# A change to a kernel

A Trainium2 kernel in raw Bass. Each change is traced through the code before it is run; then its result is given, and at the end why.

## The inputs

From the reference program:

~~~python
D_MODEL = 1024
BATCH = 1
SEQ = 256
DEPTH = 2
DEC_BATCH = 8
DEC_SEQ = 4
PAST_LEN = 1024
PAGE_SIZE = 128
HEAD_DIM = 64
ROT_DIM = HEAD_DIM // 4
ROPE_THETA = 500000.0
EPS = 1e-6
BLK = 128
NEG = -1e30
H_A = 8
Q_LORA = 384
KV_LORA = 256
NOPE_A = 64
ROPE_A = 32
V_A = 64
MLA_SCALE = (NOPE_A + ROPE_A) ** -0.5
H_B = 8
DIL_PATTERNS = ((128, 1), (512, 4), (2048, 16))
B_WINDOW = 2048
H_C = 16
KV_C = 4
C_WINDOW = 128
F_DENSE = 2816
N_EXPERTS = 8
TOP_K = 2
F_EXPERT = 3584
N_AB = (DEPTH + 1) // 2
N_C = DEPTH // 2
OFF_KV = Q_LORA
OFF_KR = Q_LORA + KV_LORA
OFF_B = Q_LORA + KV_LORA + ROPE_A
D_IN_AB = OFF_B + 3 * H_B * HEAD_DIM
D_CAT_AB = H_A * V_A + H_B * HEAD_DIM
D_QKV_C = (H_C + 2 * KV_C) * HEAD_DIM
kernel_name = 'hybrid_mla_dilated_swa_sink_moe_step'
F32 = jnp.float32
~~~

The reference program's inputs, by name, type and shape:

~~~text
x_prompt: float32 [1, 256, 1024]
x_sample: float32 [8, 4, 1024]
c_prompt: float32 [1, 1024]
c_sample: float32 [8, 1024]
cache_mla_ckv: float32 [1, 80, 128, 256]
cache_mla_krope: float32 [1, 80, 128, 32]
cache_b_k: float32 [1, 8, 1024, 8, 64]
cache_b_v: float32 [1, 8, 1024, 8, 64]
cache_c_k: float32 [1, 8, 128, 4, 64]
cache_c_v: float32 [1, 8, 128, 4, 64]
page_table: int32 [8, 8]
w_ada: float32 [2, 1024, 6144]
b_ada: float32 [2, 6144]
g_pre_mix: float32 [2, 1024]
g_post_mix: float32 [2, 1024]
g_pre_ffn: float32 [2, 1024]
g_post_ffn: float32 [2, 1024]
w_in_ab: float32 [1, 1024, 2208]
g_q_a: float32 [1, 384]
w_q_b: float32 [1, 384, 768]
g_kv_a: float32 [1, 256]
w_kv_b: float32 [1, 256, 8, 128]
w_out_ab: float32 [1, 1024, 1024]
w_ffd_in: float32 [1, 1024, 5632]
w_ffd_out: float32 [1, 2816, 1024]
w_qkv_c: float32 [1, 1024, 1536]
sinks_c: float32 [1, 16]
w_out_c: float32 [1, 1024, 1024]
w_router: float32 [1, 1024, 8]
b_router: float32 [1, 8]
w_moe_in: float32 [1, 8, 1024, 7168]
w_moe_out: float32 [1, 8, 3584, 1024]
~~~

## The kernel

This version passes the check below. Parts that the changes do not touch are left out, as marked.

~~~python
from contextlib import ExitStack
import numpy as np
import concourse.bass as bass
from concourse import mybir
F32 = mybir.dt.float32
I32 = mybir.dt.int32
U32 = mybir.dt.uint32
ALU = mybir.AluOpType
ACT = mybir.ActivationFunctionType
AX_X = mybir.AxisListType.X
D, P, KD = 1024, 128, 8
NTP, NB, TS = 256, 8, 4
NS = NB * TS
NT = NTP + NS
# ... lines 15 to 19 left out
FD, NE, FE = 2816, 8, 3584
NFD, NFE = FD // P, FE // P
# ... lines 22 to 24 left out
NA1 = 12
MLA_SCALE = float(NOPE + RA) ** -0.5
# ... lines 27 to 40 stand in the diff
C_EPS = C_CM + 128
NCST = C_EPS + 1
M_A, M_B, M_C, M_SB, M_NA, M_NB = 0, 384, 768, 1152, 1152 + BCOLS, 1152 + BCOLS + 256
NMSK = M_NB + 256
def shape_constants():
    f = np.float32
    c = np.zeros((P, NCST), f)
# ... lines 48 to 54 stand in the diff
    for half, at in ((RA // 2, C_RA), (HD // 8, C_RB)):
        inv = f(THETA) ** (-np.arange(half, dtype=f) / f(half))
        for t in range(3):
            ang = pos[t].astype(f)[:, None] * inv.astype(f)[None, :]
            cos, sin = np.cos(ang).astype(f), np.sin(ang).astype(f)
# ... lines 60 to 82 left out
def ring_plan():
    plan = [("ada0", j, 1) for j in range(12)]
# ... lines 85 to 103 left out
    at, arrived, total = {}, {}, [0] * NSLOT
    for n, (kind, j, dmas) in enumerate(plan):
        total[n % NSLOT] += 16 * dmas
        at[(kind, j)] = n
# ... lines 108 to 114 left out
def ada1_steps():
    u0 = units_of_layer0()
    at = [u for u in range(-1, len(u0) - 1) if u0[u + 1][0] in ("As", "Bs")]
    return {u: j for j, u in enumerate(at[:NA1])}
def units_of_layer1():
    out = []
    for i in range(8):
        out += [("Cs", i), ("Cp", 2 * i), ("Cp", 2 * i + 1)]
# ... lines 123 to 129 stand in the diff
    NU = len(units)
    rows_of = {"Ap": 128, "Bp": 128, "Cp": 128, "As": 32, "Bs": 32, "Cs": 64}
    ktiles_of = {"As": NPG, "Bs": 5, "Cs": 1}
    ctx = ExitStack()
    with ctx:
        def sb(name, shape, dt=F32):
# ... lines 136 to 143 stand in the diff
        o_or_q = sb("o_or_q", [P, KD * NT])
        rinv_rstd = sb("rinv_rstd", [P, 2 * NT])
        rinv, rstd = rinv_rstd[:, 0:NT], rinv_rstd[:, NT:2 * NT]
        mod = sb("mod", [P, 2, 48, 9])
        coef = sb("coef", [P, 4, KD, 9])
        cst = sb("cst", [P, NCST])
# ... lines 150 to 164 left out
        fT = work[:, 2304:4608].rearrange("p (k n) -> p k n", k=KD)
# ... lines 166 to 204 left out
                [gqkv[0:CB * NT_ADA, 0:WA], rinv_rstd[0:CB * NT_ADA, 0:WA]]]
        probsT = mixview(768).rearrange("p (b n) -> p b n", b=2)
# ... lines 207 to 224 stand in the diff
        topf = rt[:, 72:78].rearrange("p (t n) -> p t n", t=3)
        gate = rt[:, 84:96].rearrange("p (t n) -> p t n", t=3)
        oh = rt[:, 96:144].rearrange("p (w t n) -> p w t n", w=2, t=3)
        mask = rt[:, 144:168].rearrange("p (t n) -> p t n", t=3)
        gates = rt[:, 168:195].rearrange("p (n t) -> p n t", t=3)
        posm = rt[:, 195:222].rearrange("p (n t) -> p n t", t=3)
        cur = rt[:, 222:228].rearrange("p (w t) -> p w t", w=2)
        pm_t = rt[:, 232:256].rearrange("p (t n) -> p t n", t=3)
        cnt = rt[:, 256:264]
        passes = rt[:, 265:266]
        passes_i = rt[:, 267:268].bitcast(I32)
        silu_d = z[:, 22 * NT:23 * NT]
        ps = ctx.enter_context(nc.psum_tensor("ps", [P, 8 * 512], F32))
        def bank(i, n=512, at_=0, rows=P):
# ... lines 239 to 245 stand in the diff
        s_pt = sem("page_table_loaded")
        x_tp, x_cp = sem("x_transposed"), sem("x_copied")
        c_silu, c_tp, c_cp = sem("c_silu"), sem("c_transposed"), sem("c_copied")
        sq_done, sq_added, stat_done, std_done = sem("squares_done"), sem("squares_added"), sem("sums_done"), sem("std_done")
        h_part, h_done, x_upd = sem("h_before_shift"), sem("h_done"), sem("x_updated")
        ada_done, ada_row, ada_tp, ada_add = sem("ada_done"), sem("ada_rows_copied"), sem("ada_transposed"), sem("ada_added")
        z_done, z_cp, z_rdy = sem("z_done"), sem("z_copied"), sem("z_ready")
        t_done, t_cpA, t_cpV = (sem("mixer_transposes_done"), sem("mixer_transposes_copied_act"),
                               sem("mixer_transposes_copied_vec"))
        q_done, q_cp, q_rope = sem("q_done"), sem("q_copied"), sem("q_roped")
        qn_rdy = sem("qn_ready")
        bd_rdy = sem("block_diagonal_ready")
        kt_tp = [sem("cache_transposed_even"), sem("cache_transposed_odd")]
        kt_cp = [sem("cache_copied_even"), sem("cache_copied_odd")]
        sc_done, sc_cp, mx_done, ex_done, pr_done = (sem("scores_done"), sem("scores_copied"), sem("max_done"),
                                                     sem("exp_done"), sem("probs_done"))
        pt_tp, pt_cp, pv_done, pv_cp = (sem("probs_transposed"), sem("probsT_copied"), sem("pv_done"),
                                        sem("pv_copied"))
        ob_done, ob_cp = sem("b_rows_done"), sem("b_rows_copied")
        oa_done, oa_cp = sem("oa_done"), [sem("oa_copied_act"), sem("oa_copied_vec")]
        f_done, f_cp = sem("f_done"), sem("f_copied")
        gu_done, si_done, act_done = sem("gate_up_done"), sem("silu_done"), sem("act_done")
        y_tp, y_cp, s_out = sem("y_transposed"), sem("y_copied"), sem("stored")
        s_out0 = sem("stored_layer0")
        s_out1 = sem("stored_layer1")
        chain_v = sem("vector_chain")
# ... lines 272 to 280 stand in the diff
        chain_e = sem("vector_chain_experts")
        KT_BANKS = (7, 6, 2)
# ... lines 283 to 303 left out
        def t_copies(engine, copy, act, t0, t1):
            for t in range(t0, t1):
                if by_act(t) == act:
                    dst, r0, r1, n = t_dst[t]
                    engine.wait_ge(t_done, t + 1)
                    copy(dst, ps[r0:r1, 512 * (4 + t % 4):512 * (4 + t % 4) + n]).then_inc(t_cpA if act else t_cpV, 1)
# ... lines 310 to 325 left out
        for kind, j, _n in plan:
# ... lines 327 to 339 left out
        def _(sp):
# ... lines 341 to 361 left out
            def put(kind, j):
# ... lines 363 to 365 left out
                if kind == "in_ab":
                    c0, w = ((0, 384), (384, 288), (672, 512), (1184, 512), (1696, 512))[j]
# ... lines 368 to 375 left out
                elif kind in ("bk", "bv"):
                    src = t_in["cache_b_k" if kind == "bk" else "cache_b_v"][0, j].rearrange("s h d -> s (h d)")
# ... lines 378 to 380 left out
                elif kind == "mla":
                    ck, kr = t_in["cache_mla_ckv"][0], t_in["cache_mla_krope"][0]
                    with sp.Fori(0, NPG) as i:
                        page = sp.value_load(ptab[0:1, bass.ds(NPG * j + i, 1)], min_val=0, max_val=ck.shape[0] - 1)
                        sp.dma_start(ring[:, n % NSLOT, bass.ds(256 * i, 256)],
                                     ck[bass.ds(page, 1), :, :].rearrange("a s c -> (a s) c")).then_inc(s, 16)
                        sp.dma_start(ring[:, n % NSLOT, bass.ds(2048 + 64 + 96 * i, 32)],
                                     kr[bass.ds(page, 1), :, :].rearrange("a s c -> (a s) c")).then_inc(s, 16)
# ... lines 389 to 413 left out
            sp.wait_ge(s_pt, 16)
            for kind, j, _n in plan[12:]:
# ... lines 416 to 454 stand in the diff
            gp.dma_start(gqkv[:, 0:QL], t_in["g_q_a"].broadcast_to([P, QL])).then_inc(s_ld, 16)
            gp.dma_start(gqkv[:, QL:QL + KV], t_in["g_kv_a"].broadcast_to([P, KV])).then_inc(s_ld, 16)
            gp.dma_start(sinks[:, :], t_in["sinks_c"].broadcast_to([P, HC])).then_inc(s_ld, 16)
            gp.dma_start(brout[:, :], t_in["b_router"].broadcast_to([P, NE])).then_inc(s_ld, 16)
# ... lines 459 to 463 left out
            def store(dst, src, s):
                gp.dma_start(dst, src).then_inc(s, 16)
# ... lines 466 to 481 left out
            for kk in range(2):
                cols = slice(512 * kk, 512 * kk + 512)
                gp.wait_ge(y_cp, 3 * kk + 3)
# ... lines 485 to 491 left out
        def _(pe):
            mm, tp = nc.tensor.matmul, nc.tensor.transpose
# ... lines 494 to 852 left out
            for j in range(3):
                landed("qkv_c", j)
                wt = chunk("qkv_c", j, 0, 4096).rearrange("p (k m) -> p k m", k=KD)
                for t, (t0, n) in enumerate(TILES):
                    if nz >= 19:
                        pe.wait_ge(z_cp, nz - 3)
                    for k in range(KD):
                        if nz == 15:
                            pe.wait_ge(h_done, 16 + k + 1)
# ... lines 862 to 868 stand in the diff
            pe.wait_ge(z_rdy, 11)
            for k in range(2):
                tp_tiles(lambda t, n: z_c[0:n, t, 1024 + 128 * k:1152 + 128 * k], 128)
            copied(pe, nt - 1)
# ... lines 873 to 882 stand in the diff
                for k in range(KD):
                    if t == 0:
                        pe.wait_ge(h_done, 24 + k + 1)
                    last = mm(bank(0, 8, 8 * t, n), hT[:, k, t0:t0 + n], wrout[:, k, :], start=(k == 0), stop=(k == KD - 1))
# ... lines 887 to 896 left out
            for t in range(3):
                for tt in range(t + 1):
                    last = mm(bank(1, 8, 8 * t), cst[:, C_UP:C_UP + 128] if tt == t else ones, mask[:, tt, :],
                              start=(tt == 0), stop=(tt == t))
# ... lines 901 to 991 stand in the diff
            npass = pe.value_load(passes_i[0:1, :], min_val=1, max_val=MAXPASS)
            with pe.If(npass > 1):
                with pe.Fori(1, npass) as p_:
# ... lines 995 to 1001 stand in the diff
                pe.wait_ge(x_upd, 24 + 4 * kk + 4)
                for t, (t0, n) in enumerate(TILES):
                    for k in range(4):
                        last = tp(bank(3 * kk + t, 128, 128 * k, n), xT[:, 4 * kk + k, t0:t0 + n], ident)
                    last.then_inc(y_tp, 1)
        @block.scalar
        def _(act):
            def fn(out, in_, f, **kw):
                return nc.scalar.activation(out, in_, f, **kw)
            def fn_copy(out, in_):
                return fn(out, in_, ACT.Copy)
            def std(n):
                act.wait_ge(stat_done, n + 1)
                fn(rstd[:, :], bank(7, NT), ACT.Sqrt, scale=1.0 / D, bias=cst[:, C_EPS:C_EPS + 1]).then_inc(std_done, 1)
# ... lines 1016 to 1019 left out
            def f_out(L, n):
                for k in range(KD):
                    act.wait_ge(f_done, 8 * L + k + 1)
                    fn(sq[:, k, :], bank(4 + k % 2, NT), ACT.Square).then_inc(sq_done, 1)
                    fn(fT[:, k, :], bank(4 + k % 2, NT), ACT.Copy).then_inc(f_cp, 1)
# ... lines 1025 to 1031 left out
            fn(cstok, ctok, ACT.Silu).then_inc(c_silu, 1)
# ... lines 1033 to 1116 left out
            def unit_out(u):
# ... lines 1118 to 1132 left out
                elif kind == "Bs":
                    for r in range(2):
                        for j in range(4):
                            c0 = 512 * (3 + u % 2) + 32 * j + 4 * (2 * j + r)
                            last = fn(oT[64 * r:64 * r + 64, 4 + j, tok:tok + TS], ps[64 * r:64 * r + 64, c0:c0 + 4], ACT.Copy)
                else:
                    for r in range(2):
                        for j in range(2):
                            c0 = 512 * out_bank(u) + 64 * j + 16 * (2 * j + r)
# ... lines 1142 to 1182 left out
            for h in range(0, HA, 2):
                act.wait_ge(oa_done, h + 1)
                fn(oT[0:64, h // 2, :], ps[0:64, 512 * (h % 4):512 * (h % 4) + NT], ACT.Copy).then_inc(oa_cp[0], 1)
# ... lines 1186 to 1188 left out
            for f in range(NFD):
# ... lines 1190 to 1192 left out
                fn(silu_d, bank(2 * (f % 2), NT), ACT.Silu).then_inc(si_done, 1)
# ... lines 1194 to 1196 left out
            for j in range(3):
                for t, (t0, n) in enumerate(TILES):
                    act.wait_ge(z_done, nz + 1)
                    out, src = z_c[0:n, t, 512 * j:512 * j + 512], bank(nz % 4, 512, 0, n)
                    if j < 2:
                        out = out.rearrange("p (r a d) -> p a r d", a=2, r=4)
                        src = src.rearrange("p (a r d) -> p a r d", a=2, r=4)
                    fn(out, src, ACT.Copy).then_inc(z_cp, 1)
# ... lines 1205 to 1211 left out
            for t, (t0, n) in enumerate(TILES):
                for kk in range(2):
                    i = 2 * t + kk
                    act.wait_ge(htok_tp, i + 1)
                    fn(htok[t][0:n, 512 * kk:512 * kk + 512], bank(4 + i % 2, 512, 0, n), ACT.Copy).then_inc(htok_cp, 1)
            act.wait_ge(lg_cp, 1)
# ... lines 1218 to 1250 stand in the diff
            npass = act.value_load(passes_i[0:1, :], min_val=1, max_val=MAXPASS)
# ... lines 1252 to 1258 stand in the diff
            std(7)
            for i in range(6):
                kk, t = i // 3, i % 3
                n = TILES[t][1]
                act.wait_ge(y_tp, i + 1)
                fn(htok[t][0:n, 512 * kk:512 * kk + 512], bank(i, 512, 0, n), ACT.Copy).then_inc(y_cp, 1)
        @block.vector
        def _(dve):
# ... lines 1267 to 1276 left out
            def pre_norm(n, l, w):
# ... lines 1278 to 1286 left out
                V.tensor_tensor(sample(hT), sample(hT), per_batch(sh), ALU.add).then_inc(h_part, 1)
                for k in range(KD):
                    V.scalar_tensor_tensor(out=hT[:, k, 0:NTP], in0=xT[:, k, 0:NTP], scalar=coef[:, 2 * w, k, 0:1],
                                           in1=rinv[:, 0:NTP], op0=ALU.mult, op1=ALU.mult).then_inc(h_part, 1)
# ... lines 1291 to 1301 left out
            def post_norm(n, m, w):
# ... lines 1303 to 1316 left out
                base = nv[0]
# ... lines 1318 to 1328 left out
            def coefficients(l):
                for w in range(2):
                    for i, (name, blk) in enumerate((("pre", 8), ("post", 16))):
                        g = vecT[:, 96 + 32 * w + 16 * i + 8 * l:96 + 32 * w + 16 * i + 8 * l + 8].unsqueeze(2).broadcast_to([P, 8, 9])
                        src = mod[:, l, 24 * w + blk:24 * w + blk + 8, :]
# ... lines 1334 to 1429 left out
            def unit_max(u):
# ... lines 1431 to 1441 left out
                scale = MLA_SCALE if kind[0] == "A" else HD_SCALE
# ... lines 1443 to 1524 left out
            for h in range(1, HA, 2):
                dve.wait_ge(oa_done, h + 1)
                V.tensor_copy(oT[64:128, h // 2, :], ps[64:128, 512 * (h % 4):512 * (h % 4) + NT]).then_inc(oa_cp[1], 1)
            post_norm(1, 0, 0)
            pre_norm(2, 0, 1)
            for f in range(NFD):
                dve.wait_ge(si_done, f + 1)
                V.tensor_tensor(actd[:, f, :], bank(2 * (f % 2) + 1, NT), silu_d, ALU.mult).then_inc(act_done, 1)
# ... lines 1533 to 1555 left out
            V.memset(oh, 0.0)
            V.memset(gate, 0.0)
# ... lines 1558 to 1564 stand in the diff
                last = V.tensor_tensor(logit[0:n, t, :], bank(0, 8, 8 * t, n), brout[0:n, :], ALU.add)
            link(last)
            for t, (t0, n) in enumerate(TILES):
# ... lines 1568 to 1581 left out
            V.tensor_tensor(mask, oh[:, 0, :, :], oh[:, 1, :, :], ALU.add).then_inc(msk_done, 1)
# ... lines 1583 to 1603 left out
            ne = [0]
            def elink(ins, base):
                ne[0] += 1
                ins.then_inc(chain_e, 1)
                dve.wait_ge(chain_e, base + ne[0])
            def choose(e, gathered, turned, base):
                if gathered is not None:
                    dve.wait_ge(e_gat, gathered)
                    dve.wait_ge(e_ptp, turned)
                V.tensor_copy(cur[:, 0:1, :], posm[:, bass.ds(e, 1), :])
                elink(V.tensor_copy(cur[:, 1:2, :], gates[:, bass.ds(e, 1), :]), base)
                for t in range(3):
                    last = V.tensor_scalar(pick[:, t, :], iota_c, cur[:, 0, t:t + 1], None, ALU.is_equal)
# ... lines 1617 to 1644 stand in the diff
            pass_body(0, 0, 1)
            dve.wait_ge(pass_rdy, 1)
            npass = dve.value_load(passes_i[0:1, :], min_val=1, max_val=MAXPASS)
            with dve.If(npass > 1):
                with dve.Fori(1, npass) as p_:
                    dve.wait_ge(e_pick, 9 * p_)
                    ne[0] = 0
                    base = 10 * p_ - 1
# ... lines 1653 to 1659 stand in the diff
_INS = ["x_prompt", "x_sample", "c_prompt", "c_sample", "cache_mla_ckv", "cache_mla_krope", "cache_b_k", "cache_b_v",
        "cache_c_k", "cache_c_v", "page_table", "w_ada", "b_ada", "g_pre_mix", "g_post_mix", "g_pre_ffn", "g_post_ffn",
# ... lines 1662 to 1670 left out
def kernel(**inputs):
# ... lines 1672 to 1675 left out
    cst, msk = shape_constants()
    for name, a in [(n, inputs[n]) for n in _INS] + [("cst", cst), ("msk", msk)]:
        a = np.ascontiguousarray(a)
        arrays[f"in_{name}"] = a
        t_in[name] = nc.dram_tensor(f"in_{name}", a.shape, mybir.dt.from_np(a.dtype), kind="ExternalInput").ap()
# ... lines 1681 to 1685 left out
~~~

## The check

Each version is built for the chip and then run in the instruction-level simulator with its race detector on. The run must end, and the outputs must be finite and agree with the reference within bounds. A version can fail by a data race, a semaphore race, a deadlock, NaN or inf, wrong values, a read of memory that it has not written, or a refusal by the build. The simulator fills memory that was never written with NaN and refuses most reads of bytes that still belong to an earlier tile.

## Change 1, to the kernel above

~~~diff
--- before.py
+++ after.py
@@ -27,14 +27,18 @@
 HD_SCALE = float(HD) ** -0.5
 EPS, NEG = 1e-6, -1e30
 THETA = 500000.0
-CAP = 144
+NARROW, EXTRA = 64, 32
+CAP = P + EXTRA
 MAXPASS = -(-NT // CAP)
-CX = CAP - P
+PICK = CAP + 2 * P
+FCH = FE // 512
 SLOT = 4096
 NSLOT = 4
-OSLOT = 14 * 256
+NMSLOT = 7
+MIX = 14336
+TAIL = NMSLOT * SLOT
 BCOLS = 5 * 128
-C_ID, C_ONE, C_UP, C_IC, C_I8 = 0, 128, 256, 384, 384 + CAP
+C_ID, C_ONE, C_UP, C_IC, C_I8 = 0, 128, 256, 384, 384 + PICK
 C_RA = C_I8 + 8
 C_RB = C_RA + 3 * 64
 C_CM = C_RB + 3 * 32
@@ -48,7 +52,7 @@
     c[:, C_ID:C_ID + 128] = np.eye(P)
     c[:, C_ONE:C_ONE + 128] = 1
     c[:, C_UP:C_UP + 128] = np.triu(np.ones((P, P)), 1)
-    c[:, C_IC:C_IC + CAP] = np.arange(CAP)
+    c[:, C_IC:C_IC + PICK] = np.concatenate([np.arange(CAP), np.arange(P) % NARROW, P + np.arange(P) % EXTRA])
     c[:, C_I8:C_I8 + 8] = np.arange(8)
     c[:, C_EPS] = EPS
     pos = [np.arange(128), 128 + np.arange(128), PAST + np.arange(128) % TS]
@@ -123,7 +127,8 @@
     return out
 def build(nc, t_in, t_out):
     plan, at, arrived, ring_total = ring_plan()
-    NPLAN = len(plan)
+    def slot_at(kind, j):
+        return at[(kind, j)] % NSLOT
     ada1 = ada1_steps()
     units = units_of_layer0() + units_of_layer1()
     NU0 = len(units_of_layer0())
@@ -136,8 +141,9 @@
             return ctx.enter_context(nc.sbuf_tensor(name, shape, dt))
         def sem(name):
             return ctx.enter_context(nc.semaphore(name))
-        ring = sb("ring", [P, NSLOT, SLOT])
-        mix = sb("mix", [P, 4 * OSLOT])
+        big = sb("big", [P, NSLOT * SLOT + MIX])
+        ring = big[:, 0:NSLOT * SLOT].rearrange("p (s n) -> p s n", s=NSLOT)
+        mix = big[:, NSLOT * SLOT:NSLOT * SLOT + MIX]
         xT = sb("xT", [P, KD, NT])
         work = sb("work", [P, 3 * KD * NT])
         z = sb("z", [P, 6624])
@@ -207,18 +213,27 @@
         qbd = mixview(1024)
         qbd0 = qbd.rearrange("p (b j n) -> p b j n", b=NB, j=4)
         qbd1 = qbd.rearrange("p (b j n) -> p b j n", b=NB, j=2)
-        oring = mix[:, 0:4 * OSLOT].rearrange("p (s n) -> p s n", s=4)
-        acte = z[:, 0:28 * CAP].rearrange("p (f n) -> p f n", f=28)
-        hsel = z[:, 28 * CAP:36 * CAP].rearrange("p (k n) -> p k n", k=KD)
-        oeT = z[:, 36 * CAP:44 * CAP].rearrange("p (k n) -> p k n", k=KD)
-        sil = z[:, 44 * CAP:46 * CAP].rearrange("p (b n) -> p b n", b=2)
-        otok = [work[:, 0:D], work[0:CX, D:2 * D]]
+        slots = (slot_at("qkv_c", 2), slot_at("c_cache", 0), 4, 5, 6, slot_at("out_c", 0), slot_at("out_c", 1))
+        def wslot(c):
+            n = slots[c % NMSLOT]
+            return big[:, n * SLOT:n * SLOT + SLOT]
+        actT = [z[:, 0:FCH * 256].rearrange("p (j n) -> p j n", j=FCH),
+                z[:, FCH * 256:FCH * 512].rearrange("p (j n) -> p j n", j=FCH),
+                z[:, FCH * 512:FCH * 640].rearrange("p (j n) -> p j n", j=FCH)]
+        hsel = z[:, FCH * 640:FCH * 640 + KD * CAP].rearrange("p (k n) -> p k n", k=KD)
+        a_at = FCH * 640 + KD * CAP
+        a_tok = [z[:, a_at:a_at + 256], z[:, a_at + 256:a_at + 512], z[:, a_at + 512:a_at + 640]]
+        tail = big[:, TAIL:NSLOT * SLOT + MIX]
+        sil = [tail[:, 0:256], tail[:, 256:512], tail[:, 512:640]]
+        putT = [tail[:, 640:640 + NT], tail[:, 640 + NT:640 + 2 * NT]]
+        rt = tail[:, 640 + 2 * NT:2048]
+        otok = [work[:, 0:512], work[:, 512:1024], work[:, 1024:1280]]
         gpl = work[:, 2 * D:2 * D + 2]
         cnt_i = work[0:1, 2 * D + 8:2 * D + 16].bitcast(I32)
         htok = [work[:, 4608:4608 + D], work[:, 4608 + D:4608 + 2 * D], o_or_q[:, 0:D]]
-        pick = o_or_q[:, D:D + 3 * CAP].rearrange("p (t n) -> p t n", t=3)
-        putT = [o_or_q[:, D + 3 * CAP:D + 3 * CAP + NT], o_or_q[0:CX, D + 3 * CAP + NT:D + 3 * CAP + 2 * NT]]
-        rt = o_or_q[:, D + 3 * CAP + 2 * NT:2304]
+        pick = o_or_q[:, D:D + 3 * PICK].rearrange("p (t n) -> p t n", t=3)
+        E_BANK = ((0, 1, 2), (3, 1, 2))
+        G_BANK = (0, 1, 3)
         logit = rt[:, 0:24].rearrange("p (t n) -> p t n", t=3)
         top = rt[:, 24:48].rearrange("p (t n) -> p t n", t=3)
         topi = rt[:, 48:72].bitcast(U32).rearrange("p (t n) -> p t n", t=3)
@@ -239,7 +254,7 @@
             return ps[0:rows, 512 * i + at_:512 * i + at_ + n]
         ident = cst[:, C_ID:C_ID + 128]
         ones = cst[:, C_ONE:C_ONE + 128]
-        iota_c = cst[:, C_IC:C_IC + CAP]
+        iota_c = cst[:, C_IC:C_IC + PICK]
         s_in = [sem(f"ring_in{i}") for i in range(NSLOT)]
         s_ld, s_ldm = sem("loaded"), sem("loaded_vectors")
         s_xload = sem("x_loaded")
@@ -272,9 +287,10 @@
         htok_tp, htok_cp, lg_done, lg_cp = sem("htok_transposed"), sem("htok_copied"), sem("logits_done"), sem("logits_copied")
         ge_done, msk_done, pos_done, pass_rdy = sem("gate_exp_done"), sem("route_masks_done"), sem("positions_done"), sem("passes_ready")
         e_gu, e_si, e_act = sem("e_gate_up_done"), sem("e_silu_done"), sem("e_act_done")
-        e_in, e_used = [sem(f"oring_in{i}") for i in range(4)], sem("oring_used")
-        e_half, e_ocp = sem("e_out_first_half_done"), sem("e_out_copied")
-        e_tp, e_tcpA, e_tcpV = sem("e_out_transposed"), sem("e_out_tok_copied_act"), sem("e_out_tok_copied_vec")
+        e_in = [sem(f"expert_weights_in{i}") for i in range(NMSLOT)]
+        e_g, e_o = sem("e_gate_weights_used"), sem("e_out_weights_used")
+        e_t, e_tcA, e_tcV = sem("e_act_turned"), sem("e_act_turned_copied_act"), sem("e_act_turned_copied_vec")
+        e_ocA, e_ocV = sem("e_out_copied_act"), sem("e_out_copied_vec")
         e_cb, e_add = sem("combine_done"), sem("combine_added")
         e_pick, e_gat, e_gcpA, e_gcpV = sem("pick_ready"), sem("gathered"), sem("gather_copied_act"), sem("gather_copied_vec")
         e_ptp, e_pcp = sem("put_transposed"), sem("put_copied")
@@ -416,39 +432,39 @@
                 put(kind, j)
             wi = t_in["w_moe_in"][0].rearrange("e (k p) m -> p e k m", p=P)
             wo = t_in["w_moe_out"][0].rearrange("e (f p) m -> p e f m", p=P)
-            def expert_loads(it, i, half):
-                e = 2 * i + half
-                def put_in(j):
-                    c = 14 * half + j
-                    sl = (NPLAN + c) % NSLOT
-                    sp.wait_ge(e_gu, 56 * it + (2 * c + 2))
-                    for g in range(2):
-                        src = wi[:, bass.ds(e, 1), :, g * FE + 256 * j:g * FE + 256 * j + 256].rearrange("p a k m -> p (a k) m")
-                        sp.dma_start(ring[:, sl, 2048 * g:2048 * g + 2048].rearrange("p (k m) -> p k m", k=KD),
-                                     src).then_inc(s_in[sl], 16)
+            def expert_loads(it, e):
+                def put_in(j, g):
+                    src = wi[:, bass.ds(e, 1), :, g * FE + 512 * j:g * FE + 512 * j + 512].rearrange("p a k m -> p (a k) m")
+                    c = 2 * j + g
+                    sp.dma_start(wslot(c).rearrange("p (k m) -> p k m", k=KD), src).then_inc(e_in[c % NMSLOT], 16)
                 def put_out(q):
-                    sp.wait_ge(e_used, 16 * it + (8 * half + q + 1))
-                    src = wo[:, bass.ds(e, 1), 14 * (q % 2):14 * (q % 2) + 14, 256 * (q // 2):256 * (q // 2) + 256]
-                    sp.dma_start(oring[:, q % 4, :].rearrange("p (f m) -> p f m", f=14),
-                                 src.rearrange("p a f m -> p (a f) m")).then_inc(e_in[q % 4], 16)
-                for j in range(4):
-                    put_in(j)
-                for q in range(4):
-                    put_out(q)
-                for j in range(4, 14):
-                    put_in(j)
-                for q in range(4, 8):
+                    src = wo[:, bass.ds(e, 1), 4 * q:4 * q + 4, :].rearrange("p a f m -> p (a f) m")
+                    sp.dma_start(wslot(q).rearrange("p (f m) -> p f m", f=4), src).then_inc(e_in[q], 16)
+                for c in range(2 * FCH):
+                    j, g = c // 2, c % 2
+                    if c < NMSLOT:
+                        sp.wait_ge(e_o, NMSLOT * it + (c + 1))
+                    elif (c - NMSLOT) % 2 == 0:
+                        sp.wait_ge(e_g, FCH * it + ((c - NMSLOT) // 2 + 1))
+                    else:
+                        sp.wait_ge(e_gu, 3 * FCH * it + 3 * ((c - NMSLOT) // 2 + 1))
+                    put_in(j, g)
+                for q in range(FCH):
+                    j, g = (q + NMSLOT) // 2, (q + NMSLOT) % 2
+                    if g:
+                        sp.wait_ge(e_gu, 3 * FCH * it + 3 * (j + 1))
+                    else:
+                        sp.wait_ge(e_g, FCH * it + (j + 1))
                     put_out(q)
             def pass_body(it0):
-                with sp.Fori(0, NE // 2) as i:
-                    for half in range(2):
-                        expert_loads(it0 + i, i, half)
+                with sp.Fori(0, NE) as e:
+                    expert_loads(it0 + e, e)
             pass_body(0)
             sp.wait_ge(pass_rdy, 1)
             npass = sp.value_load(passes_i[0:1, :], min_val=1, max_val=MAXPASS)
             with sp.If(npass > 1):
                 with sp.Fori(1, npass) as p_:
-                    pass_body(4 * p_)
+                    pass_body(NE * p_)
         @block.gpsimd
         def _(gp):
             gp.dma_start(ptab[:, :], t_in["page_table"].rearrange("b g -> (b g)").rearrange("(a n) -> a n", a=1)).then_inc(s_pt, 16)
@@ -862,7 +878,7 @@
                         last = mm(bank(nz % 4, 512, 0, n), hT[:, k, t0:t0 + n], wt[:, k, :], start=(k == 0), stop=(k == KD - 1))
                     last.then_inc(z_done, 1)
                     nz += 1
-            mm(bank(7, 4), ident, ones[:, 0:4], start=True, stop=True).then_inc(e_gu, 2)
+            mm(bank(7, 4), ident, ones[:, 0:4], start=True, stop=True).then_inc(e_o, 1)
             pe.wait_ge(z_rdy, 8)
             for k in range(8):
                 tp_tiles(lambda t, n: z_c[0:n, t, 128 * k:128 * k + 128], 128)
@@ -873,10 +889,9 @@
             pe.wait_ge(bd_rdy, 2)
             attention1()
             pe.wait_ge(pv_cp, NU)
-            mm(bank(3, 4), ident, ones[:, 0:4], start=True, stop=True).then_inc(e_used, 4)
-            mm(bank(3, 4), ident, ones[:, 0:4], start=True, stop=True).then_inc(e_gu, 2)
+            mm(bank(3, 4), ident, ones[:, 0:4], start=True, stop=True).then_inc(e_o, 4)
             linear_out(2, "out_c", 4, KD, oT)
-            mm(bank(3, 4), ident, ones[:, 0:4], start=True, stop=True).then_inc(e_gu, 4)
+            mm(bank(3, 4), ident, ones[:, 0:4], start=True, stop=True).then_inc(e_o, 2)
             sums(5)
             sums(6)
             for t, (t0, n) in enumerate(TILES):
@@ -901,91 +916,131 @@
             for tt in range(3):
                 last = mm(bank(1, 8, 24), ones, mask[:, tt, :], start=(tt == 0), stop=(tt == 2))
             last.then_inc(pos_done, 1)
-            def gather(idx, k0=0, k1=KD):
+            def gather(idx):
                 pe.wait_ge(e_pick, idx)
-                for k in range(k0, k1):
+                for k in range(KD):
                     for t, (t0, n) in enumerate(TILES):
-                        last = mm(bank(k // 3, CAP, CAP * (k % 3)), htok[t][0:n, 128 * k:128 * k + 128], pick[0:n, t, :],
-                                  start=(t == 0), stop=(t == 2))
-                if k1 == KD:
-                    last.then_inc(e_gat, 1)
-            def turn_choice(adds):
-                pe.wait_ge(e_add, adds)
-                for w, (c0, c) in enumerate(((0, P), (P, CX))):
+                        last = mm(bank(G_BANK[k // 3], CAP, CAP * (k % 3)), htok[t][0:n, 128 * k:128 * k + 128],
+                                  pick[0:n, t, 0:CAP], start=(t == 0), stop=(t == 2))
+                last.then_inc(e_gat, 1)
+            def turn_choice(it, wide):
+                pe.wait_ge(e_add, NE * it + 2)
+                for b, c0 in ((5, 0), (6, CAP + P)) if wide else ((5, CAP),):
                     for t, (t0, n) in enumerate(TILES):
-                        tp(bank(6 + w, n, t0, c), pick[0:n, t, c0:c0 + c], ident[0:n, 0:n])
+                        tp(bank(b, n, t0), pick[0:n, t, c0:c0 + P], ident[0:n, 0:n])
                     for t, (t0, n) in enumerate(TILES):
-                        last = mm(bank(6 + w, 1, 300, c), pick[0:n, t, c0:c0 + c], cur[0:n, 1, t:t + 1], start=(t == 0), stop=(t == 2))
+                        last = mm(bank(b, 1, 300), pick[0:n, t, c0:c0 + P], cur[0:n, 1, t:t + 1], start=(t == 0), stop=(t == 2))
                 last.then_inc(e_ptp, 1)
-            def ffn_in(it, half, rows):
-                for j in range(14):
-                    c = 14 * half + j
-                    sl = (NPLAN + c) % NSLOT
-                    times = sum(1 for q in range(c + 1) if q % NSLOT == c % NSLOT)
-                    pe.wait_ge(s_in[sl], 224 * it + (ring_total[sl] + 32 * times))
-                    w = ring[:, sl, :].rearrange("p (g k m) -> p g k m", g=2, k=KD)
-                    for fb in range(2):
-                        f = 2 * j + fb
-                        pe.wait_ge(e_act, 56 * it + (28 * half + f + 1))
-                        for g in range(2):
+            def weights_in(it, c):
+                pe.wait_ge(e_in[c % NMSLOT], 48 * it + 16 * (c // NMSLOT + 1))
+            def act_turn(it, j, wide):
+                pe.wait_ge(e_act, 3 * FCH * it + (3 * j + 6))
+                if j:
+                    pe.wait_ge(e_tcA, FCH * it + j)
+                    pe.wait_ge(e_tcV, FCH * it + j)
+                for i in range(2):
+                    last = tp(bank(4, 128, 128 * i), a_tok[0][:, 128 * i:128 * i + 128], ident)
+                if wide:
+                    for i in range(2):
+                        tp(bank(4, 128, 256 + 128 * i), a_tok[1][:, 128 * i:128 * i + 128], ident)
+                    last = tp(bank(2, 128, 256), a_tok[2][:, 0:128], ident)
+                last.then_inc(e_t, 1)
+            def ffn_in(it, wide):
+                for j in range(FCH):
+                    b0, b1, b2 = E_BANK[j % 2]
+                    for g in range(2):
+                        c = 2 * j + g
+                        weights_in(it, c)
+                        w = wslot(c).rearrange("p (k m) -> p k m", k=KD)
+                        if j >= 2 and g == 0:
+                            pe.wait_ge(e_act, 3 * FCH * it + (3 * j - 2))
+                        if not wide:
                             for k in range(KD):
-                                last = mm(bank(f % 4, rows, CAP * g), w[:, g, k, 128 * fb:128 * fb + 128], hsel[:, k, 0:rows],
+                                for a in range(2):
+                                    last = mm(ps[64 * a:64 * a + 64, 512 * b0 + 256 * g:512 * b0 + 256 * g + 256],
+                                              hsel[:, k, 0:NARROW], w[:, k, 256 * a:256 * a + 256], start=(k == 0), stop=(k == KD - 1))
+                            if g:
+                                last.then_inc(e_gu, 3)
+                            else:
+                                last.then_inc(e_g, 1)
+                                if j:
+                                    act_turn(it, j - 1, wide)
+                            continue
+                        for a, b in enumerate((b0, b1)):
+                            if j and g == 0 and a == 1:
+                                act_turn(it, j - 1, wide)
+                            for k in range(KD):
+                                last = mm(bank(b, 256, 256 * g), hsel[:, k, 0:P], w[:, k, 256 * a:256 * a + 256],
                                           start=(k == 0), stop=(k == KD - 1))
-                        last.then_inc(e_gu, 1)
-                    if j == 6:
-                        turn_choice(16 * it + (8 * half + 2))
-            def ffn_out(it, half, rows):
-                for q in range(8):
-                    pr, f2 = q // 2, q % 2
-                    pe.wait_ge(e_in[q % 4], 64 * it + (32 * half + 16 * (q // 4) + 16))
-                    pe.wait_ge(e_act, 56 * it + (28 * half + 14 * f2 + 14 + 4))
-                    w = oring[:, q % 4, :].rearrange("p (f m) -> p f m", f=14)
-                    for m in range(2):
-                        if f2 == 0 and pr:
-                            pe.wait_ge(e_ocp, 16 * it + (8 * half + 2 * pr + m - 1))
-                        for f in range(14):
-                            last = mm(bank(4 + m, rows), w[:, f, 128 * m:128 * m + 128], acte[:, 14 * f2 + f, 0:rows],
-                                      start=(f2 == 0 and f == 0), stop=(f2 == 1 and f == 13))
-                        if f2 == 1 and m == 0:
-                            last.then_inc(e_half, 1)
-                    last.then_inc(e_used, 1)
-            def out_transposes(it, half):
-                pe.wait_ge(e_ocp, 16 * it + (8 * half + 8))
-                pe.wait_ge(e_pcp, 2 * it + (half + 1))
-                for k in range(KD):
-                    tp(bank(6 + k // 4, 128, 128 * (k % 4)), oeT[:, k, 0:P], ident)
-                    last = tp(bank(3 + 2 * (k // 4), 128, 128 * (k % 4), CX), oeT[:, k, P:CAP], ident)
-                last.then_inc(e_tp, 1)
-            def combine(it, half, wide):
-                pe.wait_ge(e_tcpA, 4 * it + (2 * half + 2))
-                pe.wait_ge(e_tcpV, 4 * it + (2 * half + 2))
-                for k in range(KD):
-                    if k >= 3:
-                        pe.wait_ge(e_add, 16 * it + (8 * half + k))
-                    out = bank((6, 7, 5)[k % 3], NT)
-                    last = mm(out, otok[0][:, 128 * k:128 * k + 128], putT[0], start=True, stop=not wide)
+                            if g:
+                                last.then_inc(e_gu, 1)
+                        if j and g == 0:
+                            pe.wait_ge(e_tcA, FCH * it + j)
+                        for k in range(KD):
+                            for r in range(4):
+                                last = mm(ps[32 * r:32 * r + 32, 512 * b2 + 128 * g:512 * b2 + 128 * g + 128],
+                                          hsel[:, k, P:CAP], w[:, k, 128 * r:128 * r + 128], start=(k == 0), stop=(k == KD - 1))
+                        last.then_inc(e_gu if g else e_g, 1)
+                    if j == 2:
+                        turn_choice(it, wide)
+            def ffn_out(it, wide):
+                pe.wait_ge(e_pcp, it + 1)
+                for q in range(FCH):
+                    weights_in(it, 2 * FCH + q)
+                    pe.wait_ge(e_tcA, FCH * it + (q + 1))
+                    pe.wait_ge(e_tcV, FCH * it + (q + 1))
+                    w = wslot(q).rearrange("p (f m) -> p f m", f=4)
+                    for i in range(4):
+                        first, final = q == 0 and i == 0, q == FCH - 1 and i == 3
+                        half, m = i // 2, i % 2
+                        for d in range(2):
+                            if wide:
+                                last = mm(bank(5 + d), actT[half][:, q, 128 * m:128 * m + 128], w[:, i, 512 * d:512 * d + 512],
+                                          start=first, stop=final)
+                            else:
+                                last = mm(ps[64 * d:64 * d + 64, 512 * 5:512 * 6],
+                                          actT[0][:, q, 128 * m + 64 * half:128 * m + 64 * half + 64],
+                                          w[:, i, 512 * d:512 * d + 512], start=first, stop=final)
+                        if wide:
+                            for r in range(4):
+                                last = mm(ps[32 * r:32 * r + 32, 512 * 7:512 * 7 + 256], actT[2][:, q, 32 * i:32 * i + 32],
+                                          w[:, i, 256 * r:256 * r + 256], start=first, stop=final)
+                    last.then_inc(e_o, 1)
+                    if q == 0:
+                        act_turn(it, FCH - 1, wide)
+            def combine(it, wide):
+                pe.wait_ge(e_ocA, it + 1)
+                pe.wait_ge(e_ocV, it + 1)
+                for i, k in enumerate((0, 4, 1, 5, 2, 6, 3, 7)):
+                    if i >= 3:
+                        pe.wait_ge(e_add, NE * it + i)
+                    out = bank((5, 6, 7)[i % 3], NT)
+                    d = k // 4
+                    c0 = 128 * (k % 4)
                     if wide:
-                        last = mm(out, otok[1][:, 128 * k:128 * k + 128], putT[1], start=False, stop=True)
+                        r = k // 2
+                        mm(out, otok[d][:, c0:c0 + 128], putT[0], start=True, stop=False)
+                        last = mm(out, otok[2][32 * r:32 * r + 32, 128 * (k % 2):128 * (k % 2) + 128], putT[1][32 * r:32 * r + 32, :],
+                                  start=False, stop=True)
+                    else:
+                        last = mm(out, otok[0][64 * d:64 * d + 64, c0:c0 + 128], putT[0][64 * d:64 * d + 64, :], start=True, stop=True)
                     last.then_inc(e_cb, 1)
-            def expert(it, i, p_, half):
-                pe.wait_ge(e_gcpA, 2 * it + p_ + (half + 1))
-                pe.wait_ge(e_gcpV, 2 * it + p_ + (half + 1))
-                wide = pe.value_load(cnt_i[0:1, bass.ds(2 * i + half, 1)], min_val=0, max_val=NT) > p_ * CAP + P
-                def body(rows):
-                    ffn_in(it, half, rows)
-                    ffn_out(it, half, rows)
-                    gather(2 * it + p_ + (half + 2), 0, 3)
-                    out_transposes(it, half)
-                    gather(2 * it + p_ + (half + 2), 3, KD)
-                    combine(it, half, rows > P)
+            def expert(it, e, p_):
+                pe.wait_ge(e_gcpA, it + p_ + 1)
+                pe.wait_ge(e_gcpV, it + p_ + 1)
+                wide = pe.value_load(cnt_i[0:1, bass.ds(e, 1)], min_val=0, max_val=NT) > p_ * CAP + NARROW
+                def body(wide):
+                    ffn_in(it, wide)
+                    ffn_out(it, wide)
+                    gather(it + p_ + 2)
+                    combine(it, wide)
                 with pe.If(wide):
-                    body(CAP)
+                    body(True)
                 with pe.Else():
-                    body(P)
+                    body(False)
             def pass_body(it0, p_):
-                with pe.Fori(0, NE // 2) as i:
-                    for half in range(2):
-                        expert(it0 + i, i, p_, half)
+                with pe.Fori(0, NE) as e:
+                    expert(it0 + e, e, p_)
             pe.wait_ge(pass_rdy, 1)
             gather(1)
             pass_body(0, 0)
@@ -995,7 +1050,7 @@
                     pe.wait_ge(e_gcpA, 9 * p_)
                     pe.wait_ge(e_gcpV, 9 * p_)
                     gather(9 * p_ + 1)
-                    pass_body(4 * p_, p_)
+                    pass_body(NE * p_, p_)
             pe.wait_ge(e_add, 64 * npass + 2)
             sums(7)
             for kk in range(2):
@@ -1218,33 +1273,34 @@
             fn(gate[:, :, 1:2], gate[:, :, 0:1], ACT.Exp).then_inc(ge_done, 1)
             def gather_copy(idx):
                 act.wait_ge(e_gat, idx)
-                fn(hsel[:, 0:3, :], bank(0, 3 * CAP).rearrange("p (k n) -> p k n", k=3), ACT.Copy)
-                fn(hsel[:, 6:8, :], bank(2, 2 * CAP).rearrange("p (k n) -> p k n", k=2), ACT.Copy).then_inc(e_gcpA, 1)
-            def expert(it, p_, half):
-                for f in range(NFE):
-                    act.wait_ge(e_gu, 56 * it + (28 * half + f + 9))
-                    act.wait_ge(e_act, 56 * it + (28 * half + f + 3))
-                    fn(sil[:, f % 2, :], bank(f % 4, CAP), ACT.Silu).then_inc(e_si, 1)
-                    if f == 15:
-                        act.wait_ge(e_ptp, 2 * it + (half + 1))
-                        for w, c in enumerate((P, CX)):
-                            fn(putT[w], bank(6 + w, NT, 0, c), ACT.Copy)
-                            last = fn(gpl[0:c, w:w + 1], bank(6 + w, 1, 300, c), ACT.Copy)
+                fn(hsel[:, 0:3, :], bank(G_BANK[0], 3 * CAP).rearrange("p (k n) -> p k n", k=3), ACT.Copy)
+                fn(hsel[:, 6:8, :], bank(G_BANK[2], 2 * CAP).rearrange("p (k n) -> p k n", k=2), ACT.Copy).then_inc(e_gcpA, 1)
+            def expert(it, p_):
+                def turned_copy(j):
+                    act.wait_ge(e_t, FCH * it + (j + 1))
+                    fn(actT[2][:, j, :], bank(2, 128, 256), ACT.Copy).then_inc(e_tcA, 1)
+                for j in range(FCH):
+                    if j:
+                        turned_copy(j - 1)
+                    if j == 3:
+                        act.wait_ge(e_ptp, it + 1)
+                        for w in range(2):
+                            fn(putT[w], bank(5 + w, NT), ACT.Copy)
+                            last = fn(gpl[:, w:w + 1], bank(5 + w, 1, 300), ACT.Copy)
                         last.then_inc(e_pcp, 1)
-                for pr in range(4):
-                    act.wait_ge(e_half, 8 * it + (4 * half + pr + 1))
-                    fn(oeT[:, 2 * pr, :], bank(4, CAP), ACT.Copy).then_inc(e_ocp, 1)
-                    act.wait_ge(e_used, 16 * it + (8 * half + 2 * pr + 6))
-                    fn(oeT[:, 2 * pr + 1, :], bank(5, CAP), ACT.Copy).then_inc(e_ocp, 1)
-                act.wait_ge(e_pcp, 2 * it + (half + 1))
-                act.wait_ge(e_tp, 2 * it + (half + 1))
-                for kk in range(2):
-                    fn(otok[0][:, 512 * kk:512 * kk + 512], bank(6 + kk), ACT.Copy, scale=gpl[:, 0:1]).then_inc(e_tcpA, 1)
-                gather_copy(2 * it + p_ + (half + 2))
+                    for i, b in enumerate(E_BANK[j % 2]):
+                        act.wait_ge(e_gu, 3 * FCH * it + (3 * j + i + 1))
+                        act.wait_ge(e_act, 3 * FCH * it + (3 * j + i + 1))
+                        fn(sil[i], bank(b, 256 if i < 2 else 128), ACT.Silu).then_inc(e_si, 1)
+                turned_copy(FCH - 1)
+                act.wait_ge(e_o, FCH * it + (FCH + NMSLOT))
+                act.wait_ge(e_pcp, it + 1)
+                fn(otok[0], bank(5), ACT.Copy, scale=gpl[:, 0:1])
+                fn(otok[2], bank(7, 256), ACT.Copy, scale=gpl[:, 1:2]).then_inc(e_ocA, 1)
+                gather_copy(it + p_ + 2)
             def pass_body(it0, p_):
-                with act.Fori(0, NE // 2) as i:
-                    for half in range(2):
-                        expert(it0 + i, p_, half)
+                with act.Fori(0, NE) as e:
+                    expert(it0 + e, p_)
             gather_copy(1)
             pass_body(0, 0)
             act.wait_ge(pass_rdy, 1)
@@ -1252,7 +1308,7 @@
             with act.If(npass > 1):
                 with act.Fori(1, npass) as p_:
                     gather_copy(9 * p_ + 1)
-                    pass_body(4 * p_, p_)
+                    pass_body(NE * p_, p_)
             act.wait_ge(e_add, 64 * npass + 2)
             for k in range(KD):
                 fn(sq[:, k, :], fT[:, k, :], ACT.Square).then_inc(sq_done, 1)
@@ -1558,7 +1614,7 @@
             V.memset(posm, -1.0)
             V.memset(topf, 0.0)
             V.memset(gates, 0.0).then_inc(e_add, 2)
-            V.memset(cnt, 0.0).then_inc(e_act, 4)
+            V.memset(cnt, 0.0).then_inc(e_act, 3)
             link(V.memset(fT, 0.0))
             dve.wait_ge(lg_done, 1)
             for t, (t0, n) in enumerate(TILES):
@@ -1617,28 +1673,34 @@
                 last.then_inc(e_pick, 1)
             def gather_copy(idx):
                 dve.wait_ge(e_gat, idx)
-                V.tensor_copy(hsel[:, 3:6, :], bank(1, 3 * CAP).rearrange("p (k n) -> p k n", k=3)).then_inc(e_gcpV, 1)
-            def expert(it, i, p_, half, base):
-                for f in range(NFE):
-                    dve.wait_ge(e_si, 56 * it + (28 * half + f + 1))
-                    V.tensor_tensor(acte[:, f, :], bank(f % 4, CAP, CAP), sil[:, f % 2, :], ALU.mult).then_inc(e_act, 1)
-                    if f == 17:
-                        choose(2 * i + (half + 1), 2 * it + p_ + (half + 1), 2 * it + (half + 1), base)
-                dve.wait_ge(e_pcp, 2 * it + (half + 1))
-                dve.wait_ge(e_tp, 2 * it + (half + 1))
-                for kk in range(2):
-                    V.tensor_scalar(otok[1][:, 512 * kk:512 * kk + 512], bank(3 + 2 * kk, 512, 0, CX), gpl[0:CX, 1:2], None,
-                                    ALU.mult).then_inc(e_tcpV, 1)
-                gather_copy(2 * it + p_ + (half + 2))
-                for k in range(KD):
-                    dve.wait_ge(e_cb, 16 * it + (8 * half + k + 1))
-                    V.tensor_tensor(fT[:, k, :], bank((6, 7, 5)[k % 3], NT), fT[:, k, :], ALU.add).then_inc(e_add, 1)
+                V.tensor_copy(hsel[:, 3:6, :], bank(G_BANK[1], 3 * CAP).rearrange("p (k n) -> p k n", k=3)).then_inc(e_gcpV, 1)
+            def expert(it, e, p_, base):
+                def turned_copy(j):
+                    dve.wait_ge(e_t, FCH * it + (j + 1))
+                    V.tensor_copy(actT[0][:, j, :], bank(4, 256))
+                    V.tensor_copy(actT[1][:, j, :], bank(4, 256, 256)).then_inc(e_tcV, 1)
+                for j in range(FCH):
+                    if j:
+                        turned_copy(j - 1)
+                    if j == 4:
+                        choose(e + 1, it + p_ + 1, it + 1, base)
+                    for i, b in enumerate(E_BANK[j % 2]):
+                        w = 256 if i < 2 else 128
+                        dve.wait_ge(e_si, 3 * FCH * it + (3 * j + i + 1))
+                        V.tensor_tensor(a_tok[i], bank(b, w, w), sil[i], ALU.mult).then_inc(e_act, 1)
+                turned_copy(FCH - 1)
+                dve.wait_ge(e_o, FCH * it + (FCH + NMSLOT))
+                dve.wait_ge(e_pcp, it + 1)
+                V.tensor_scalar(otok[1], bank(6), gpl[:, 0:1], None, ALU.mult).then_inc(e_ocV, 1)
+                gather_copy(it + p_ + 2)
+                for i, k in enumerate((0, 4, 1, 5, 2, 6, 3, 7)):
+                    dve.wait_ge(e_cb, NE * it + (i + 1))
+                    V.tensor_tensor(fT[:, k, :], bank((5, 6, 7)[i % 3], NT), fT[:, k, :], ALU.add).then_inc(e_add, 1)
             def pass_body(it0, p_, base):
-                with dve.Fori(0, NE // 2) as i:
+                with dve.Fori(0, NE) as e:
                     ne[0] = 0
-                    for half in range(2):
-                        expert(it0 + i, i, p_, half, base + 2 * i)
-                assert ne[0] == 2
+                    expert(it0 + e, e, p_, base + e)
+                assert ne[0] == 1
             ne[0] = 0
             choose(0, None, None, 0)
             gather_copy(1)
@@ -1653,7 +1715,7 @@
                     elink(V.tensor_scalar(posm[:, :, :], posm[:, :, :], float(-CAP), None, ALU.add), base)
                     choose(0, 9 * p_, 8 * p_, base)
                     gather_copy(9 * p_ + 1)
-                    pass_body(4 * p_, p_, 10 * p_ + 1)
+                    pass_body(NE * p_, p_, 10 * p_ + 1)
             dve.wait_ge(e_add, 64 * npass + 2)
             post_norm(7, 3, 1)
     return nc
~~~

### Trace

1. Hunks in order.
- Constants: `CAP` 160, `PICK` 416, `FCH` 7, `NMSLOT` 7, `TAIL` 28672; `cst` gains 272 columns.
- The iota becomes 0..159, then `%64`, then `128+%32`.
- `slot_at` is added; `ring` and `mix` become views of `big`.
- New views: `wslot`, `actT`, `a_tok`, `sil`, `putT`, `rt` (moved into `tail`), `otok`, `pick`, `E_BANK`, `G_BANK`.
- New semaphores: `e_in[7]`, `e_g`, `e_o`, `e_t`, `e_tcA/V`, `e_ocA/V`.
- SP issues 21 loads per expert. PE primes `e_o` with 1, 4, 2.
- The expert bodies on PE, ACT and DVE are rewritten; `e_act` is primed with 3.

2. Bounds and space. `z` ends at 4480+1280+640 = 6400 of 6624. `pick` ends at 1024+1248 = 2272 of 2304. `rt` has 832 columns and needs 268. A gather bank holds 480 of 512 columns. The printed tensors in bytes: 122880+9216+27648+26496+9216+2304+3456+1152+4900 = 207268, against about 208 KiB (212992) in the Trainium skill's "SBUF — State Buffer". That leaves 5724 bytes; the growth is 1088. The other allocations are left out, so the total cannot be formed.

3. Are the first loads safe? `c=0` waits `e_o>=1`, raised after the qkv matmuls. `c=1..4` wait 2..5, raised after `pe.wait_ge(pv_cp, NU)`; these are the cache slot and `big[16384:28672]`, part of `mix`. `c=5,6` wait 6 and 7, raised after `linear_out`. The plan is left out, but the removed priming (2, 2, 4, at two per slot, starting from `NPLAN % NSLOT`) freed four slots at those same three points. Slot 6 ends at `TAIL`, so no load reaches `rt`.

4. Steady loads. `c=7` reuses slot 0 and waits `e_g>=7it+1`. `c=8` reuses slot 1 and waits `e_gu>=21it+3`, the last matmul of j=0, g=1. `c=13` follows chunk 6 and waits `e_g>=7it+4`. `put_out(0)` follows chunk 7 (j=3, g=1) with `e_gu>=21it+12`; `put_out(6)` follows chunk 13 with `21it+21`. Expert `it` at `c<7` waits `7it+c+1`, which is 7 primed plus `7(it-1)+c+1`. Each slot has its own semaphore and takes three loads per expert, each gated on PE's use of the one before, matching `48*it + 16*(c//7+1)`. Both branches raise `e_gu` by 21, `e_g` by 7, `e_o` by 7 and `e_t` by 7.

5. Banks in `ffn_in`, wide. After product (j,i), `e_act` is 3j+i+4.
- Bank b0 at j=2 waits 4, product (0,0); at j=6 it waits 16, product (4,0).
- Can bank 1, shared by both parities, be overwritten early? `act_turn(j-1)` precedes `a == 1` and waits 3j+3, product (j-1,2). Banks 1 and 2 are free by then.
- The transpose into bank 2 at column 256 is read by ACT; PE's next bank 2 write stands behind `pe.wait_ge(e_tcA, FCH*it + j)`.
- Bank 4 is rewritten only behind `e_tcV`. For j=0, `ffn_out` at q=6 of the previous expert waited `e_tcA` and `e_tcV` in full.
- Silu (j,i) waits `e_act>=3j+i+1`, product (j-1,i), which frees `sil[i]`. DVE reads a bank only after `e_si`, when ACT has moved to another bank.
- DVE rewrites `a_tok` after `turned_copy(j-1)`, which waits `e_t`.

6. A cycle? ACT and DVE at j need `e_t>=j`; PE raises it behind the products of j-1 and the copies of j-2. ACT at j=3 needs `e_ptp`, raised after j=2 behind `e_add>=8it+2`, which DVE finished in the previous expert. `act_turn(6)` follows q=0 of `ffn_out`, and q=6 is the first to need it. `choose` at j=4 supplies `e_pick` before the gather. Every wait is fed by an earlier point.

7. Banks 5 to 7. `turn_choice` writes behind `e_add`, `ffn_out` behind `e_pcp`, and that `e_add` wait also frees bank 7. ACT reads 5 and 7, DVE reads 6, both at `e_o>=7it+14`. `combine` waits `e_ocA` and `e_ocV`; i=3 waits `8it+3`, the first add given the primed 2. The gather writes banks 0, 1, 3 after `act_turn(6)` saw every product, and the next expert waits `e_gcpA` and `e_gcpV`.

8. Accumulation flags. The Trainium skill's "PSUM — Partial Sum Buffer" says a start clears bits per bank and quadrant, and that groups in different quadrants are independent. The interleaved groups `ps[32r:32r+32]` and `ps[64a:64a+64]` occupy disjoint quadrants. The g=1 start follows a finished g=0 group and clears bits only. The page also warns about two row tiles of one tiling mode writing one bank. In `combine`, neighbouring tiles go to banks 5, 6, 7 in turn, and a bank's reuse waits `e_add`. The wide pair in one bank is a full 128-row matmul and one 32-row tile, which are not two tiles of one mode.

9. Legality. Output at partition 96 and operands `otok[2][96:128]`, `putT[1][96:128]` appear at r=3. The Trainium skill's "TensorE: Matmul & The Clock Gate" lists tile positions 0, 32, 64 and 96, taken from the operands' start partitions; both operands start at 32r. It also states that matmuls end in program order, which supports the increments on `last`. Free sizes are at most 512, and each DVE product takes one PSUM input.

10. Values, wide. Bank 4 holds feature blocks 0..3, so `actT[i//2]` at `128*m` pairs with `w[:, i, :]`, row block 4q+i. Extra tokens sit at partition 32r+token with features 128r+c; after the transpose column 32i+token holds block i. The output row 32r+token holds columns 256r onward, and `r = k//2` with `128*(k%2)` selects block k. `putT[1]` repeats positions 128..159 four times, as needed.

11. Values, narrow. Partition 64a+token holds features 256a+c. Transpose i puts block 2a+i at column `128i+64a`, which is `128*m + 64*half`. Output partition 64d+token holds columns 512d onward, and `putT[0]` from the `%64` columns repeats positions 0..63. The branch needs a count at most `p_*CAP+64`, so no token is dropped. `MAXPASS` remains 2.

12. Stale reads. In the narrow branch ACT and DVE still read banks 1, 2, 4, 6 and 7 where PE wrote nothing new; PE uses none of those results. Banks 1 and 2 were filled 512 wide by the qkv matmuls, bank 4 by the `htok` transposes, bank 7 over `NT` columns for `std`. Bank 6 beyond column 288 is filled by any wide expert; its earlier writers are left out, so it matters only if expert 0 has at most 64 tokens, against a mean of 72. `rt` now lies in the tail of `mix`: `oh`, `gate`, `posm`, `topf`, `gates` and `cnt` are memset first, and `logit` is written per tile over `0:n`. The readers of `top` and `pm_t` are left out.

13. Weighing. The printed lines show no fault that is certain on every schedule. The possible ones rank as a build refusal over space or the 32-wide tiles, then a never-written read in `rt` or bank 6, then a bank objection to the wide pair in `combine`. The riskiest new access is bank 2, shared by matmuls, a transpose and two readers; `pe.wait_ge(e_act, 3*FCH*it + (3*j + 6))` and the `e_tcA` wait close it. The version is expected to pass.

Verdict before the run: it passes the check (chance of passing: 62 in 100).

### Result

The version passed the check. It also gave the right result on a Trainium2 chip.

## Why change 1 passed

A near version failed with a data race:

~~~text
PsumBankConflict: PSUM bank conflict (core 0): Activation READ(ps) and the earlier PE WRITE(ps) both use PSUM bank 2, partitions 0-31, and nothing orders them: the earlier instruction is PE instruction #2978 and engine Activation is only synchronized with PE instructions through #2969.
Prior Instruction I-4789 :  PE Matmult out=[dt.float32@ps_set+1024:[[4096, 32], [1, 128]]] in=[dt.float32@big_set+16384:[[30720, 128], [1, 128]], dt.float32@z_set+4608:[[6624, 128], [1, 32]]] start_tensor_calc=True stop_tensor_calc=False tile_size=(128, 32) tile_position=(0, 0) 
[cut]
~~~

From that version to this one:

~~~diff
--- before.py
+++ after.py
@@ -975,4 +975,6 @@
                             if g:
                                 last.then_inc(e_gu, 1)
+                        if j and g == 0:
+                            pe.wait_ge(e_tcA, FCH * it + j)
                         for k in range(KD):
                             for r in range(4):
~~~

The tightest place is PSUM bank 2 in the wide branch. Both parities of `E_BANK` use it, and `act_turn` also transposes into it with `tp(bank(2, 128, 256), a_tok[2][:, 0:128], ident)`, which ACT reads in `turned_copy`. PE's next write there is held by `pe.wait_ge(e_tcA, FCH * it + j)` under `if j and g == 0`; `e_tcA` rises on that ACT copy.

The near version lacks this wait. Its PE write is `ps_set+1024`, 32 partitions by 128 columns: bank 2, column 0, r=0, g=0. `z_set+4608` is 4480+128, `hsel[:, 0, P:CAP]`. `big_set+16384` is slot 4, `wslot(2)`, so j=1. The ACT read is cut from the message, but the code leaves only `turned_copy(0)` unordered, since the bank 2 Silu of j=0 ends before `act_turn(0)` and that of j=1 waits on `e_gu`: #2978 lies nine instructions after #2969, which fits the transpose that raises `e_t`, eight `a == 1` matmuls, then this one.

The columns differ (0 to 127 written, 256 to 383 read). The rule comes from the Trainium skill's "PSUM — Partial Sum Buffer" and agrees with the message: two engines in one bank and quadrant collide even at different addresses. No chip run of the near version is shown; this version gave the right result there.

The trace in hindsight. The forecast was right. Step 5 decided it, by finding the bank 2 write behind the `e_tcA` wait; step 13 ranked that access riskiest, and it is the wait the near version lacks. One clause of step 5 is false: after the Silu with i=2, ACT does not move to another bank, because its next read is `turned_copy(j)` in bank 2 again. That read stays clear of DVE's product only through `e_t`, which PE raises behind the `e_act` wait in `act_turn`.

Step 3 inferred the slot order from the removed priming, the plan being left out. Step 2 could not form the space total. Step 12 rested on unseen writers of bank 6 and unseen readers of `top` and `pm_t`. The pass settles, for these inputs, the space, the 32-wide tiles, the stale reads and the wide pair in `combine`. Which experts took the narrow branch is not shown.

To carry over. When a change packs a transpose result into spare columns of a PSUM bank that matmuls also write, check that the next PE write to that bank waits for the copy that reads those columns; disjoint columns in one bank and quadrant give no protection.
